# A change to a kernel

A Trainium2 kernel in Tile for eight cores. Each change is traced through the code before it is run; then its result is given, and at the end why.

## The inputs

From the reference program:

~~~python
D_MODEL = 1024
BATCH = 1
SEQ = 512
DEPTH = 2
GRID_W = 64
CTX_LEN = 256
HEAD_DIM = 64
GQA_Q_HEADS = 8
GQA_KV_HEADS = 2
GQA_GROUP = GQA_Q_HEADS // GQA_KV_HEADS
DIFF_HEADS = 4
DIFF_V_DIM = 2 * HEAD_DIM
CONV_CH = 512
CONV_WIDTH = 31
D_FF = -(-8 * D_MODEL // (3 * 256)) * 256
Q_BLOCK = 128
ROPE_THETA = 10000.0
EPS = 1e-6
ATTN_SCALE = HEAD_DIM ** -0.5
GQA_Q_W = GQA_Q_HEADS * HEAD_DIM
GQA_KV_W = GQA_KV_HEADS * HEAD_DIM
DIFF_QK_W = DIFF_HEADS * 2 * HEAD_DIM
DIFF_V_W = DIFF_HEADS * DIFF_V_DIM
CONV_IN_W = 2 * CONV_CH
IN_WIDTHS = (GQA_Q_W, GQA_KV_W, GQA_KV_W, DIFF_QK_W, DIFF_QK_W, DIFF_V_W, CONV_IN_W)
D_IN = sum(IN_WIDTHS)
IN_OFFSETS = tuple(int(v) for v in np.cumsum(IN_WIDTHS)[:-1])
N_BRANCH = 3
kernel_name = "hybrid_gqa_diffattn_conformer_prefix_dit"
~~~

The reference program's inputs, by name, type and shape, before any split over the cores:

~~~text
x: bfloat16 [1, 512, 1024]
c: bfloat16 [1, 1024]
ctx: bfloat16 [1, 256, 1024]
c_ctx: bfloat16 [1024]
w_mod: bfloat16 [2, 1024, 6144]
b_mod: bfloat16 [2, 6144]
g_norm1: bfloat16 [2, 1024]
w_in: bfloat16 [2, 1024, 3328]
w_gate: bfloat16 [2, 1024, 3072]
b_gate: bfloat16 [2, 3072]
g_q_gqa: bfloat16 [2, 64]
g_k_gqa: bfloat16 [2, 64]
g_q_diff: bfloat16 [2, 64]
g_k_diff: bfloat16 [2, 64]
lambda_q1: bfloat16 [2, 64]
lambda_k1: bfloat16 [2, 64]
lambda_q2: bfloat16 [2, 64]
lambda_k2: bfloat16 [2, 64]
g_subln: bfloat16 [2, 128]
w_dw: bfloat16 [2, 31, 512]
b_dw: bfloat16 [2, 512]
g_conv_ln: bfloat16 [2, 512]
b_conv_ln: bfloat16 [2, 512]
w_a: bfloat16 [2, 512, 1024]
w_b: bfloat16 [2, 512, 1024]
w_c: bfloat16 [2, 512, 1024]
w_out: bfloat16 [2, 1024, 1024]
g_norm2: bfloat16 [2, 1024]
w_ffn_in: bfloat16 [2, 1024, 5632]
w_ffn_out: bfloat16 [2, 2816, 1024]
~~~

## The kernel

This version passes the check below. Parts that the changes do not touch are left out, as marked.

~~~python
import math
import ml_dtypes
import numpy as np
from concourse import bass, mybir
AF = mybir.ActivationFunctionType
ALU = mybir.AluOpType
AX = mybir.AxisListType
BF = mybir.dt.bfloat16
F32 = mybir.dt.float32
I32 = mybir.dt.int32
FR = mybir.dt.float32r
G8 = [list(range(8))]
# ... lines 13 to 15 left out
NT = 768
CT = 256
# ... lines 18 to 46 left out
class Kernel:
    def __init__(self, tc, ins, outs):
        self.tc, self.nc, self.ins, self.out = tc, tc.nc, ins, outs[0]
        self.cm = None
        self.recent = []
    def open_block(self, name, sems, bufs, skip=0):
# ... lines 53 to 55 left out
        self.cm = self.tc.collective(
            replica_groups=G8, shared_outs=[t[:] for t in self.r.values()], sems=sems + skip, stream=name
        )
        self.cc = self.cm.__enter__()
        self.free = list(self.cc.sems)[skip:]
# ... lines 61 to 63 left out
    def send(self, *transfers):
        sem = self.free.pop(0)
# ... lines 66 to 69 left out
    def load(self, out, in_, pace=None):
        nc = self.nc
        if pace is not None:
            if len(self.recent) >= pace:
                nc.sync.keepalive_nop([nc.sync.lower_ap(self.recent[-pace])])
            self.recent.append(out)
        nc.sync.dma_start(out=out, in_=in_)
    def fence(self, ap):
        self.nc.sync.keepalive_nop([self.nc.sync.lower_ap(ap)])
    def psA(self):
        return self.pA.tile([128, 2, 512], F32, name="psA", tag="A")
    def psS(self):
        return self.pS.tile([128, 512], F32, name="psS", tag="S")
    def psT(self):
        return self.pS.tile([128, 1024], BF, name="psT", tag="S")
    def rsqrt(self, v, n, eps):
        y = self.sb.tile([128, n], F32, name="rs_y", tag=f"rs_y{n}", bufs=3)
        x = self.sb.tile([128, n], F32, name="rs_x", tag=f"rs_x{n}", bufs=3)
        self.nc.gpsimd.tensor_scalar(out=x[:], in0=v, scalar1=eps, scalar2=None, op0=ALU.add)
        self.nc.gpsimd.tensor_tensor(out=y[:], in0=x[:], in1=self.mhalf[:, 0:n], op=ALU.pow)
# ... lines 90 to 125 stand in the diff
                self.ffn_phase(1)
    def open_b0(self):
        sb = self.sb
        b = {f"sr{c}": (sb, [128, 8, 2], F32, {"tag": f"sr{c}"}) for c in range(3)}
        b.update({f"hT{c}": (self.ph, [128, 8, CT], FR, {}) for c in range(3)})
        self.open_block("b0", 6, b, skip=40)
    def open_attn(self, l):
        sb = self.sb
        lat = l == 1
        chunks = (1, 2) if lat else (0, 1, 2)
        b = {}
        if not lat:
            b["csr0"] = (sb, [128, 8, 4], F32, {"tag": "csr0"})
        b["csr1"] = (sb, [128, 8, 8], F32, {"tag": "csr1"})
        for c in chunks:
            b[f"og{c}"] = (sb, [128, 4, CT], BF, {"tag": f"og{c}"})
            b[f"od{c}"] = (sb, [128, 8, 128], BF, {"tag": f"od{c}"})
            b[f"oc{c}"] = (sb, [128, 4, CT], BF, {"tag": f"oc{c}"})
        self.open_block(f"at{l}", (len(chunks) * 3 + (1 if lat else 2)), b)
    def open_ffn(self, l):
        sb, ph = self.sb, self.ph
        chunks = (1, 2) if l else (0, 1, 2)
        b = {}
        for c in chunks:
            b[f"m{c}"] = (ph, [128, 8, CT], BF, {"tag": f"hT{c}_0"})
            b[f"sr{c}"] = (sb, [128, 8, 2], F32, {"tag": f"sr{c}"})
            b[f"h{c}"] = (ph, [128, 8, CT], BF, {"tag": f"hT{c}_1"})
        for c in chunks[:2]:
            b[f"f{c}"] = (ph, [128, 8, 2, CT], BF, {"tag": "hr", "bufs": 2})
            b[f"fb{c}"] = (ph, [128, 6, CT], BF, {"tag": "hrb", "bufs": 2})
        n = len(chunks) * 3 + 2
# ... lines 157 to 161 left out
    def open_next(self):
        sb, ph = self.sb, self.ph
        b = {"f2": (ph, [128, 8, 2, CT], BF, {"tag": "hr", "bufs": 2}), "fb2": (ph, [128, 6, CT], BF, {"tag": "hrb", "bufs": 2})}
        for c in range(3):
            b[f"sr{c}"] = (sb, [128, 8, 2], F32, {"tag": f"sr{c}"})
            b[f"hT{c}"] = (ph, [128, 8, CT], BF, {"tag": f"hT{c}_0"})
        self.open_block("nx", 7, b)
    def setup(self):
        nc, sb, ins = self.nc, self.sb, self.ins
# ... lines 171 to 177 left out
        W = self.W = [{}, {}]
# ... lines 179 to 183 left out
        cin = self.ph.tile([16, 128], BF, name="cin")
        load(cin[0:8, :], ins["c"][0].rearrange("(k p) -> k p", p=128))
        load(cin[8:16, :], ins["c_ctx"].rearrange("(k p) -> k p", p=128))
# ... lines 187 to 192 left out
        self.wmod(0, [0, 1])
# ... lines 194 to 198 left out
        self.onesr = sb.tile([128, 128], FR, name="onesr")
        nc.vector.tensor_copy(self.onesr[:], onesf[:, 64:192])
        self.half = sb.tile([128, 2, 128], FR, name="half")
        nc.vector.tensor_copy(self.half[:, 1], onesf[:, 0:128])
        nc.vector.memset(onesf[:, 0:64], 1.0)
        nc.vector.memset(onesf[:, 128:192], 0.0)
        nc.vector.tensor_copy(self.half[:, 0], onesf[:, 64:192])
# ... lines 206 to 213 left out
        nc.scalar.activation(out=cth[:], in_=cin[:], func=AF.Tanh, scale=0.5)
        nc.vector.scalar_tensor_tensor(out=cth[:], in0=cth[:], scalar=1.0, in1=cin[:], op0=ALU.add, op1=ALU.mult)
# ... lines 216 to 228 left out
        self.vec = sb.tile([128, 90], F32, name="vec")
        nc.vector.tensor_copy(self.vec[:, 0:16], pv[:, 0:16])
        self.xf = sb.tile([128, NT], F32, name="xf")
        for c in range(3):
            px = self.psT()
            for b in range(2):
                nc.tensor.transpose(px[:, b * 128 : (b + 1) * 128], xin[:, 2 * c + b, :], self.idb[:])
            nc.vector.tensor_copy(self.xf[:, c * CT : (c + 1) * CT], px[:, 0:CT])
        self.mod = [sb.tile([128, 6, 2], F32, name=f"mod{l}") for l in range(2)]
        self.aa = [sb.tile([128, 2, 2], F32, name=f"aa{l}") for l in range(2)]
        self.gtm = [sb.tile([128, 2, 2], F32, name=f"gtm{l}") for l in range(2)]
    def setup2(self):
# ... lines 241 to 247 stand in the diff
            cs = slice(64 * h, 64 * h + 64)
            load(vrow2[6:8, cs], ins["b_dw"][:, :])
            load(vrow2[8:10, cs], ins["g_conv_ln"][:, :])
            load(vrow2[10:12, cs], ins["b_conv_ln"][:, :])
            load(vrow2[12:74, cs], ins["w_dw"].rearrange("l t c -> (l t) c"))
        gsub = self.ph.tile([128, 2, 128], BF, name="gsub")
        load(gsub[:], ins["g_subln"][:, :].partition_broadcast(128))
        lamt = self.ph.tile([128, 4, 2, 64], BF, name="lamt")
        for i, nm in enumerate(("lambda_q1", "lambda_k1", "lambda_q2", "lambda_k2")):
            load(lamt[:, i], ins[nm][:, :].partition_broadcast(128))
        self.idr = sb.tile([128, 128], FR, name="idr")
        nc.vector.tensor_copy(self.idr[:], self.idf[:])
        self.k0 = sb.tile([64, NT], FR, name="k0")
        self.q0 = sb.tile([64, NT], FR, name="q0")
        self.kd = sb.tile([128, NT], FR, name="kd")
        self.qd = sb.tile([128, 384], FR, name="qd")
# ... lines 264 to 272 left out
        nc.vector.tensor_copy(self.vec[:, 16:90], pv[:, 0:74])
        wh = sb.tile([128, 62], F32, name="wh")
        nc.vector.tensor_scalar_mul(out=wh[:], in0=self.vec[:, 28:90], scalar1=0.5)
        id2 = sb.tile([128, 64], F32, name="id2")
        nc.vector.tensor_tensor(out=id2[:], in0=self.idf[:, 0:64], in1=self.idf[:, 64:128], op=ALU.add)
        self.wh, self.id2 = wh, id2
        self.hb = sb.tile([128, 6], F32, name="hb")
        nc.vector.tensor_scalar_mul(out=self.hb[:], in0=self.vec[:, 16:22], scalar1=0.5)
        self.lnh = sb.tile([128, 4], F32, name="lnh")
        nc.vector.tensor_scalar_mul(out=self.lnh[:], in0=self.vec[:, 24:28], scalar1=0.5)
        self.gsubs, self.nlam = [], []
        for l in range(2):
# ... lines 285 to 287 left out
            self.gsubs.append(gsl)
# ... lines 289 to 292 left out
            nc.vector.tensor_reduce(out=ld[:], in_=lp[:], axis=AX.X, op=ALU.add)
# ... lines 294 to 296 left out
            nc.vector.tensor_scalar(out=nl[:], in0=nl[:], scalar1=-lam_init, scalar2=None, op0=ALU.add)
            self.nlam.append(nl)
        self.wd = [self.build_wd(0)]
    def wmod(self, l, qs):
        W = self.W[l].setdefault("mod", {})
        src = self.ins["w_mod"][l].rearrange("(k p) (q n) -> q p k n", p=128, q=6)
        for q in qs:
            W[q] = self.ph.tile([128, 8, 128], BF, name=f"wmod{l}_{q}", tag="wst", bufs=4 if l == 0 and q < 2 else 3)
            self.load(W[q][:], src[q][:, :, bass.ds(self.spid * 128, 128)], pace=3)
# ... lines 306 to 322 left out
    def weights0(self):
        nc, w, ph = self.nc, self.W[0], self.ph
        w["qkv"] = ph.tile([128, 8, 448], FR, name="wqkv0")
        w["dq"] = ph.tile([128, 8, 128], FR, name="wdq0")
        w["cv"] = ph.tile([128, 8, 128], FR, name="wcv0")
        w["g"] = ph.tile([128, 3, 8, 128], FR, name="wg0")
        c = self.win_cols(0)
        def via(dst, *srcs):
            st = ph.tile([128, 8, 128], BF, name="wst", tag="wst", bufs=4)
            o = 0
            for s in srcs:
                n = s.shape[-1]
                self.load(st[:, :, o : o + n], s, pace=3)
                o += n
            nc.scalar.copy(dst, st[:, :, 0:o])
        q = w["qkv"]
        via(q[:, :, 0:128], c["gq"], c["gk"])
        via(q[:, :, 128:256], c["dk"])
        via(w["dq"][:], c["dq"])
        via(q[:, :, 256:320], c["gv"])
        via(q[:, :, 320:448], c["dv"])
        self.later = lambda: (
            via(w["cv"][:], c["ca"], c["cg"]),
            [via(w["g"][:, i], s) for i, s in enumerate(self.gate_cols(0))],
        )
    def weights1(self):
        w, ph = self.W[1], self.ph
        w["qkv"] = ph.tile([128, 8, 448], BF, name="wqkv1")
        w["dq"] = ph.tile([128, 8, 128], BF, name="wdq1")
        w["cv"] = ph.tile([128, 8, 128], BF, name="wcv1")
        w["g"] = ph.tile([128, 3, 8, 128], BF, name="wg1")
        c = self.win_cols(1)
        o = 0
        for nm in ("gq", "gk", "dk", "gv", "dv"):
            n = c[nm].shape[-1]
            self.load(w["qkv"][:, :, o : o + n], c[nm], pace=3)
            o += n
        self.load(w["dq"][:], c["dq"], pace=3)
        self.load(w["cv"][:, :, 0:64], c["ca"], pace=3)
        self.load(w["cv"][:, :, 64:128], c["cg"], pace=3)
        for i, s in enumerate(self.gate_cols(1)):
            self.load(w["g"][:, i], s, pace=3)
    def weights2(self, l):
        w, ins = self.W[l], self.ins
# ... lines 367 to 376 left out
    def weights3(self, l):
        w, ins = self.W[l], self.ins
        fin = ins["w_ffn_in"][l].rearrange("(k p) n -> p k n", p=128)
        w["fi"] = self.ph.tile([128, 8, 2, FS], BF, name=f"wfi{l}", tag="wfi")
        self.load(w["fi"][:, :, 0, :], fin[:, :, bass.ds(self.spid * FS, FS)], pace=3)
        self.load(w["fi"][:, :, 1, :], fin[:, :, bass.ds(self.spid * FS + FF, FS)], pace=3)
        w["fo"] = self.ph.tile([128, 8, 2, 128], BF, name=f"wfo{l}", tag="wfo")
        w["fo2"] = self.ph.tile([128, 6, 128], BF, name=f"wfo2{l}", tag="wfo2")
        srci = ins["w_ffn_out"][l].rearrange("(R i) n -> i R n", R=8)
        for k in range(2):
            self.load(w["fo"][:, :, k, :], srci[k * 128 : (k + 1) * 128], pace=3)
        srcr = ins["w_ffn_out"][l].rearrange("(R i) n -> R i n", R=8)
        for a in range(6):
            self.load(w["fo2"][:, a, :], srcr[:, 256 + a * 16 : 272 + a * 16, :], pace=3)
    def tables(self, l):
        nc, sb, ph = self.nc, self.sb, self.ph
        rr = ph.tile([128, 6, 128], F32, name="rr", tag="hrb", bufs=2)
        gg = ph.tile([128, 2, 4, 64], F32, name="gg", tag="hrb", bufs=2)
        gb = ph.tile([128, 4, 64], BF, name="gb", tag="gb")
        rt, rtd = rr[:, 0:4, :], rr[:, 4:6, :]
        for i, nm in enumerate(("g_q_gqa", "g_k_gqa", "g_k_diff", "g_q_diff")):
            self.load(gb[:, i], self.ins[nm][l : l + 1, :].partition_broadcast(128))
        self.load(rt, self.rope_d.rearrange("(b p) n -> p b n", p=128))
        src = self.rope_d.rearrange("(c r p) n -> p c r n", r=2, p=128)
        for c in range(2):
            self.load(rtd[:, c : c + 1, :], src[:, c, bass.ds(self.spid % 2, 1), :])
        gs, gsw = gg[:, 0], gg[:, 1]
        for i in range(4):
            nc.vector.tensor_scalar_mul(out=gs[:, i], in0=gb[:, i], scalar1=0.125 if i in (0, 3) else 1.0)
        gv = gs.rearrange("p i (a h f) -> p (i a) h f", h=2, f=16)
        gw = gsw.rearrange("p i (a h f) -> p (i a) h f", h=2, f=16)
        for h in range(2):
            nc.vector.tensor_copy(gw[:, :, h, :], gv[:, :, 1 - h, :])
        CG = sb.tile([128, 2, 10, 64], F32, name=f"CG{l}", tag="CG")
# ... lines 411 to 417 stand in the diff
                for hd, ty in enumerate(tys):
                    nc.vector.tensor_tensor(
                        out=Tv[:, :, hd, :], in0=tab, in1=g[:, ty, :].unsqueeze(1).to_broadcast([128, 2, 64]), op=ALU.mult
                    )
                nc.vector.tensor_tensor(
                    out=T[:, c, 8:10, :],
                    in0=rtd[:, c, o : o + 64].unsqueeze(1).to_broadcast([128, 2, 64]),
# ... lines 425 to 430 stand in the diff
        nc.vector.tensor_copy(GC[:, 8:10, :], gs[:, 3, :].unsqueeze(1).to_broadcast([128, 2, 64]))
        self.CG, self.SG, self.GC = CG, SG, GC
    def build_wd(self, l):
        wd = self.sb.tile([128, 31, 64], BF, name=f"wd{l}", tag="wd")
        self.nc.vector.tensor_tensor(
            out=wd[:],
            in0=self.id2[:].unsqueeze(1).to_broadcast([128, 31, 64]),
            in1=self.wh[:, l * 31 : (l + 1) * 31].unsqueeze(2).to_broadcast([128, 31, 64]),
            op=ALU.mult,
        )
        return wd
    def mods(self, l, qs):
        nc = self.nc
        q0, n = qs[0], len(qs)
        pm = self.psS()
        for i, q in enumerate(qs):
            for k in range(8):
                nc.tensor.matmul(
                    pm[:, 4 * i : 4 * i + 4], lhsT=self.W[l]["mod"][q][:, k, :], rhs=self.cT[:, k, :], start=(k == 0), stop=(k == 7)
                )
        m = self.mod[l]
        mv = m[:, q0 : q0 + n, :]
        pv = pm[:, 0 : 4 * n].rearrange("p (q v s) -> p q v s", v=2, s=2)
        nc.vector.tensor_tensor(
            out=mv, in0=pv[:, :, 0, :], in1=self.vec[:, l * 6 + q0 : l * 6 + q0 + n].unsqueeze(2).to_broadcast([128, n, 2]), op=ALU.add
        )
        nc.vector.tensor_tensor(out=mv, in0=pv[:, :, 1, :], in1=mv, op=ALU.add)
        if 1 in qs:
            self.scale_col(l, 0)
        if 4 in qs:
            self.scale_col(l, 1)
        if 5 in qs:
            for i, q in ((0, 2), (1, 5)):
                nc.vector.tensor_scalar_mul(out=self.gtm[l][:, i, :], in0=m[:, q, :], scalar1=0.5)
    def scale_col(self, l, i):
        nc = self.nc
        nc.vector.tensor_scalar(
# ... lines 468 to 470 left out
            scalar2=self.vec[:, 12 + 2 * i + l : 13 + 2 * i + l],
            op0=ALU.add,
            op1=ALU.mult,
        )
    def norm_a(self, i, c, key):
        nc, sb = self.nc, self.sb
        xs = self.xf[:, c * CT : (c + 1) * CT]
        sq = sb.tile([128, CT], BF, name="sq", tag="sq", bufs=2)
        nc.scalar.activation(out=sq[:], in_=xs, func=AF.Square, scale=1.0 / 32)
        ps = self.psS()
        for b in range(2):
            nc.tensor.matmul(ps[:, b : b + 1], lhsT=sq[:, b * 128 : (b + 1) * 128], rhs=self.onesb[:], start=True, stop=True)
        st = sb.tile([128, 2], F32, name="st", tag="st", bufs=3)
        nc.vector.tensor_copy(st[:], ps[:, 0:2])
        self.send((self.r[key][:], st[:], "R p f -> S p R f", None))
    def norm_b(self, l, i, c, key, dst):
        nc, sb = self.nc, self.sb
        s = 1 if c == 0 else 0
        xs = self.xf[:, c * CT : (c + 1) * CT]
        ss = sb.tile([128, 2], F32, name="ss", tag="ss", bufs=3)
        nc.vector.tensor_reduce(out=ss[:], in_=self.r[key][:].rearrange("p r b -> p b r"), axis=AX.X, op=ALU.add)
        rs = self.rsqrt(ss[:], 2, EPS)
        dg = sb.tile([128, 2, 128], FR, name="dg", tag="dg", bufs=2)
        for b in range(2):
            nc.vector.tensor_scalar(out=dg[:, b], in0=self.idf[:], scalar1=rs[:, b : b + 1], scalar2=None, op0=ALU.mult)
        pb = self.psS()
        nc.tensor.matmul(pb[:, 0:CT], lhsT=self.onesr[:], rhs=dg[:].rearrange("p b t -> p (b t)"), start=True, stop=True)
        hf = sb.tile([128, CT], F32, name="hf", tag="hf")
        nc.vector.scalar_tensor_tensor(
            out=hf[:], in0=xs, scalar=self.aa[l][:, i, s : s + 1], in1=pb[:, 0:CT], op0=ALU.mult, op1=ALU.mult
        )
        wide = l == 0 and i == 0
# ... lines 503 to 509 stand in the diff
            lt = lambda k: hT[:, k, b * 128 : (b + 1) * 128]
            for k in range(8):
                nc.tensor.matmul(
                    ps[:, 0, b * 256 : (b + 1) * 256], lhsT=lt(k), rhs=w["qkv"][:, k, 0:256], start=(k == 0), stop=(k == 7)
                )
            for k in range(8):
                nc.tensor.matmul(
                    ps[:, 1, 128 + b * 192 : 320 + b * 192], lhsT=lt(k), rhs=w["qkv"][:, k, 256:448], start=(k == 0), stop=(k == 7)
                )
        n = 8
        if queries:
            n = 10
            if l == 0:
                hq = ph.tile([128, 8, 128], FR, name="hq", tag="hq")
                nc.scalar.copy(hq[:], hT[:, :, bass.ds(self.apar * 128, 128)])
            for k in range(8):
                nc.tensor.matmul(
                    ps[:, 1, 0:128],
                    lhsT=hq[:, k, :] if l == 0 else hT[:, k, bass.ds(self.par * 128, 128)],
                    rhs=w["dq"][:, k, :],
# ... lines 530 to 535 stand in the diff
        sc = ph.tile([128, 3, 640], F32, name="sc", tag="hr", bufs=2)
        nc.scalar.activation(out=sc[:, 0, 0 : n * 64], in_=pq, func=AF.Square, scale=0.125)
        ss = sb.tile([128, n], F32, name="qss", tag=f"qss{n}", bufs=2)
        nc.vector.tensor_reduce(out=ss[:], in_=d3(sc[:, 0, 0 : n * 64]), axis=AX.X, op=ALU.add)
        rs = self.rsqrt(ss[:], n, EPS)
        xn = sc[:, 0, 0 : n * 64]
        nc.vector.tensor_tensor(out=d3(xn), in0=d3(pq), in1=rs[:].unsqueeze(2).to_broadcast([128, n, 64]), op=ALU.mult)
# ... lines 543 to 549 stand in the diff
        parts = [m1]
        if c:
            v = lambda a: a.rearrange("p (g h f) -> p g h f", h=2, f=16)
            sg = self.SG[:, c - 1].rearrange("p n d -> p (n d)")
            for h in range(2):
                nc.vector.tensor_tensor(
                    out=v(t2[:, 0 : n * 64])[:, :, h, :],
                    in0=v(xn)[:, :, 1 - h, :],
                    in1=v(sg[:, 0 : n * 64])[:, :, h, :],
# ... lines 559 to 564 stand in the diff
        for src, dst in blocks:
            for j, m in enumerate(parts):
                nc.tensor.matmul(
# ... lines 568 to 578 stand in the diff
        for k in range(8):
            nc.tensor.matmul(ps[:, 0:CT], lhsT=w["cv"][:, k, :], rhs=hT[:, k, :], start=(k == 0), stop=(k == 7))
        tg = sb.tile([64, CT], F32, name="cvt", tag="cvt")
        nc.scalar.activation(out=tg[:], in_=ps[64:128, 0:CT], func=AF.Tanh, scale=0.5)
        u = self.uc if c == 0 else self.ul
        o = 15 + (0 if c == 0 else (c - 1) * CT)
        for h in range(2):
            nc.vector.scalar_tensor_tensor(
                out=u[64 * h : 64 * h + 64, o : o + CT], in0=tg[:], scalar=1.0, in1=ps[0:64, 0:CT], op0=ALU.add, op1=ALU.mult
            )
    def conv_a(self, l, lat):
        nc, sb = self.nc, self.sb
        u = self.ul if lat else self.uc
# ... lines 592 to 598 stand in the diff
                if t >= 31:
# ... lines 600 to 614 stand in the diff
            for b in range(nb):
                o = (v * nb + b) * 2
                nc.tensor.matmul(pst[:, o : o + 2], lhsT=y[:, v, b * 128 : (b + 1) * 128], rhs=self.mask2[:], start=True, stop=True)
        n = 2 * nb
        st = sb.tile([128, 2 * n], F32, name="cst", tag="cst", bufs=2)
        nc.vector.tensor_scalar_mul(out=st[:], in0=pst[:, 0 : 2 * n], scalar1=1.0 / 512)
        self.send((self.r[f"csr{int(lat)}"][:], st[:], "R p f -> S p R f", None))
        return y
    def conv_b(self, l, lat, y):
        nc, sb = self.nc, self.sb
        hs = 256 if lat else 128
        nb = hs // 128
        n = 2 * nb
        sr = self.r[f"csr{int(lat)}"]
        ss = sb.tile([128, 2, n], F32, name="css", tag="css", bufs=2)
        nc.vector.tensor_reduce(
            out=ss[:].rearrange("p v n -> p (v n)"), in_=sr[:].rearrange("p r n -> p n r"), axis=AX.X, op=ALU.add
        )
        var = sb.tile([128, n], F32, name="cvar", tag="cvar", bufs=2)
        nc.vector.tensor_tensor(out=var[:], in0=ss[:, 0], in1=ss[:, 0], op=ALU.mult)
        nc.vector.tensor_tensor(out=var[:], in0=ss[:, 1], in1=var[:], op=ALU.subtract)
        nc.vector.tensor_scalar(out=var[:], in0=var[:], scalar1=0.0, scalar2=None, op0=ALU.max)
# ... lines 637 to 643 stand in the diff
                nc.vector.tensor_scalar(out=dg[:, (j % 2) * nb + j // 2], in0=self.idf[:], scalar1=sc[:, j : j + 1], scalar2=None, op0=ALU.mult)
            for h in range(2):
                nc.tensor.matmul(
                    pb[:, v, 0:hs],
                    lhsT=self.half[:, h],
                    rhs=dg[:, h * nb : (h + 1) * nb].rearrange("p b t -> p (b t)"),
                    start=(h == 0),
                    stop=(h == 1),
                )
        z = sb.tile([128, hs], F32, name="cz", tag="cz")
        nc.vector.tensor_tensor(out=z[:], in0=y[:, 0], in1=pb[:, 0, 0:hs], op=ALU.mult)
        nc.vector.tensor_tensor(out=z[:], in0=z[:], in1=pb[:, 1, 0:hs], op=ALU.subtract)
        nc.vector.tensor_scalar(
            out=z[:], in0=z[:], scalar1=self.lnh[:, l : l + 1], scalar2=self.lnh[:, 2 + l : 3 + l], op0=ALU.mult, op1=ALU.add
        )
        th = sb.tile([128, hs], F32, name="cth2", tag="cth2")
        nc.scalar.activation(out=th[:], in_=z[:], func=AF.Tanh)
        o = sb.tile([128, hs], BF, name="co", tag="co", bufs=2)
        nc.vector.scalar_tensor_tensor(out=o[:], in0=th[:], scalar=1.0, in1=z[:], op0=ALU.add, op1=ALU.mult)
# ... lines 663 to 669 left out
    def score(self, q, k, nkey, p):
        nc, sb = self.nc, self.sb
        ps = self.psA()
        pf = ps[:].rearrange("p a b -> p (a b)")
# ... lines 674 to 679 left out
        nc.scalar.activation(out=p, in_=pf[:, 0:nkey], func=AF.Exp, bias=mx[:], accum_out=sm[:])
# ... lines 681 to 683 left out
    def flip(self, p, nk):
        nc, sb = self.nc, self.sb
# ... lines 686 to 691 left out
        nc.scalar.copy(pT[:, h : 2 * h], pt[:, h : 2 * h])
        return pT
    def gqa_a(self, l, c, b):
        nc, sb = self.nc, self.sb
# ... lines 696 to 698 left out
        r = self.score(self.q0[:, t0 : t0 + 128], self.k0, n, p[:, 0:n])
        nc.vector.tensor_scalar(out=p[:, 0:n], in0=p[:, 0:n], scalar1=r[:], scalar2=None, op0=ALU.mult)
        return p
    def gqa_b(self, l, c, b, p):
        nc, sb = self.nc, self.sb
        nk = 2 if c == 0 else 6
        pT = self.flip(p, nk)
        if b == 0:
            self.pog = self.psS()
# ... lines 708 to 710 left out
        if b == 1:
            ogs = sb.tile([64, CT], BF, name="ogs", tag="ogs", bufs=2)
            nc.scalar.copy(ogs[:], self.pog[0:64, 0:CT])
            self.send((self.r[f"og{c}"][:], ogs[:], "R (a b) f -> S (R b) a f", {"a": 4}))
    def diff_a(self, l, c):
        nc, sb = self.nc, self.sb
# ... lines 717 to 719 left out
        for m in range(2):
            rows = slice(64 * m, 64 * m + 64)
            r.append(self.score(self.qd[rows, c * 128 : (c + 1) * 128], self.kd[rows], n, pp[:, m, 0:n]))
# ... lines 723 to 725 left out
        nc.vector.scalar_tensor_tensor(
            out=p[:, 0:n], in0=pp[:, 0, 0:n], scalar=r[0][:], in1=pp[:, 1, 0:n], op0=ALU.mult, op1=ALU.add
        )
        return p
    def diff_b(self, l, c, p):
        nc, sb = self.nc, self.sb
        nk = 2 if c == 0 else 6
        pT = self.flip(p, nk)
        po = self.psS()
# ... lines 735 to 738 left out
        nc.scalar.activation(out=sq[:], in_=po[:, 0:128], func=AF.Square, scale=1.0 / math.sqrt(128.0), accum_out=ss[:])
        rs = self.rsqrt(ss[:], 1, EPS)
        db = sb.tile([128, 128], BF, name="db", tag="db", bufs=2)
        nc.vector.scalar_tensor_tensor(out=db[:], in0=po[:, 0:128], scalar=rs[:], in1=self.gsubs[l][:], op0=ALU.mult, op1=ALU.mult)
        pt = self.psT()
        nc.tensor.transpose(pt[:, 0:128], db[:], self.idb[:])
        ods = sb.tile([128, 128], BF, name="ods", tag="ods", bufs=2)
        nc.scalar.copy(ods[:], pt[:, 0:128])
        self.send((self.r[f"od{c}"][:], ods[:], "R p f -> S p R f", None))
    def attention(self, l):
        chunks = (1, 2) if l else (0, 1, 2)
        units = []
        for c in chunks:
# ... lines 752 to 780 stand in the diff
            ("w_a", self.ro[f"og{c}"][:]),
            ("w_b", self.ro[f"od{c}"][:].rearrange("p (h r) t -> p h (r t)", r=2)),
            ("w_c", self.ro[f"oc{c}"][:]),
        )
        for q, (nm, src) in enumerate(srcs):
            ps = self.psS()
            for k in range(4):
                nc.tensor.matmul(ps[:, 0:CT], lhsT=w[nm][:, k, :], rhs=src[:, k, :], start=(k == 0), stop=(k == 3))
            nc.vector.scalar_tensor_tensor(
                out=tg[:, q], in0=tg[:, q, :], scalar=1.0, in1=ps[:, 0:CT], op0=ALU.add, op1=ALU.mult
            )
        nc.vector.tensor_tensor(out=tg[:, 0], in0=tg[:, 0], in1=tg[:, 1], op=ALU.add)
        mg = sb.tile([128, CT], BF, name="mg", tag="mg", bufs=2)
        nc.vector.tensor_tensor(out=mg[:], in0=tg[:, 0], in1=tg[:, 2], op=ALU.add)
        self.send((self.r[f"m{c}"][:], mg[:], "R p f -> S p R f", None))
    def out_proj(self, l, c):
        nc, w = self.nc, self.W[l]
        mr = self.r[f"m{c}"]
        ps = self.psS()
        for k in range(8):
            nc.tensor.matmul(ps[:, 0:CT], lhsT=w["out"][:, k, :], rhs=mr[:, k, :], start=(k == 0), stop=(k == 7))
        self.residual(l, 0, c, ps)
        self.norm_a(1, c, f"sr{c}")
    def residual(self, l, i, c, ps):
# ... lines 805 to 807 left out
        nc.vector.scalar_tensor_tensor(
            out=xs, in0=ps[:, 0:CT], scalar=self.gtm[l][:, i, s : s + 1], in1=xs, op0=ALU.mult, op1=ALU.add
        )
    def ffn_in(self, l, c, hT):
        nc, sb, w = self.nc, self.sb, self.W[l]
        hid = sb.tile([128, 3, CT], BF, name="hid", tag="hid", bufs=2)
        for j in range(3):
            n = 128 if j < 2 else 96
            ps = self.psS()[:].rearrange("p (g t) -> p g t", g=2)
            for g in range(2):
                for k in range(8):
                    nc.tensor.matmul(
                        ps[0:n, g, :], lhsT=w["fi"][:, k, g, j * 128 : j * 128 + n], rhs=hT[:, k, :], start=(k == 0), stop=(k == 7)
                    )
            th = self.ph.tile([128, CT], F32, name="fth", tag="fth")
            nc.scalar.activation(out=th[0:n], in_=ps[0:n, 0, :], func=AF.Tanh, scale=0.5)
            s = self.ph.tile([128, CT], F32, name="fs", tag="fs", bufs=2)
            nc.vector.scalar_tensor_tensor(out=s[0:n], in0=th[0:n], scalar=1.0, in1=ps[0:n, 0, :], op0=ALU.add, op1=ALU.mult)
            nc.vector.tensor_tensor(out=hid[0:n, j], in0=s[0:n], in1=ps[0:n, 1, :], op=ALU.mult)
# ... lines 827 to 834 left out
    def ffn_out(self, l, c, hr, hr2):
        nc, w = self.nc, self.W[l]
        ps = self.psS()
        n = 0
        for r in range(8):
            for k in range(2):
                nc.tensor.matmul(ps[:, 0:CT], lhsT=w["fo"][:, r, k, :], rhs=hr[:, r, k, :], start=(n == 0), stop=False)
                n += 1
        for a in range(6):
            nc.tensor.matmul(ps[:, 0:CT], lhsT=w["fo2"][:, a, :], rhs=hr2[:, a, :], start=False, stop=(a == 5))
        self.residual(l, 1, c, ps)
    def finish(self, c):
        nc, sb = self.nc, self.sb
        xb = sb.tile([128, CT], BF, name="xb", tag="sq", bufs=2)
        nc.scalar.copy(xb[:], self.xf[:, c * CT : (c + 1) * CT])
        pt = self.psT()
        for b in range(2):
            nc.tensor.transpose(pt[:, b * 128 : (b + 1) * 128], xb[:, b * 128 : (b + 1) * 128], self.idb[:])
        xo = sb.tile([128, 2, 128], BF, name="xo", tag="mg", bufs=2)
        nc.vector.tensor_copy(xo[:].rearrange("p b f -> p (b f)"), pt[:, 0:CT])
        xr = self.r[f"x{c}"]
        self.send((xr[:], xo[:], "R p b f -> S p R b f", None))
        for b in range(2):
            t0 = (c - 1) * CT + b * 128
# ... lines 859 to 873 stand in the diff
        self.open_ffn(l)
        for c in chunks:
            self.merge(l, c)
# ... lines 877 to 882 stand in the diff
            self.weights2(1)
# ... lines 884 to 906 stand in the diff
~~~

## The check

Each version is built for the chip and then run in the instruction-level simulator with its race detector on. The run must end, and the outputs must be finite and agree with the reference within bounds. A version can fail by a data race, a semaphore race, a deadlock, NaN or inf, wrong values, a read of memory that it has not written, or a refusal by the build. The simulator fills memory that was never written with NaN and refuses most reads of bytes that still belong to an earlier tile. Tile gives a tile its slot at its first write; tiles of one tag take their slots in the order in which the code first writes them, while other ready work may be reordered; a deadlock over slots is found when the kernel is built.

## Change 1, to the kernel above

~~~diff
--- before.py
+++ after.py
@@ -90,36 +90,33 @@
         return y
     def run(self):
         tc = self.tc
-        E = mybir.EngineType
         with (
             tc.sbuf_pool(name="sb", bufs=1) as self.sb,
             tc.psum_pool(name="pA", bufs=2) as self.pA,
             tc.psum_pool(name="pS", bufs=4) as self.pS,
-            tc.manual_schedule(engines={E.Pool, E.SP}),
+            tc.manual_schedule(),
         ):
             with tc.sbuf_pool(name="p0", bufs=1) as self.ph:
-                with tc.manual_schedule():
-                    self.setup()
-                    self.open_b0()
-                    for c in range(3):
-                        self.norm_a(0, c, f"sr{c}")
-                    self.mods(0, [0, 1])
-                    self.weights0()
-                    for c in range(3):
-                        self.norm_b(0, 0, c, f"sr{c}", f"hT{c}")
+                self.setup()
+                self.open_b0()
+                for c in range(3):
+                    self.norm_a(0, c, f"sr{c}")
+                self.mods(0, [0, 1])
+                self.weights0()
+                for c in range(3):
+                    self.norm_b(0, 0, c, f"sr{c}", f"hT{c}")
                 self.setup2()
                 self.project(0)
-                self.fence(self.hlast)
+                self.attention(0)
             with tc.sbuf_pool(name="p1", bufs=1, reuse_waits="tile") as self.ph:
                 self.recent = []
                 self.weights2(0)
                 self.wmod(0, [2, 3, 4, 5])
                 self.weights3(0)
+                self.wmod(1, range(6))
+                self.weights1()
                 self.mods(0, [2, 3])
                 self.mods(0, [4, 5])
-                self.wmod(1, range(6))
-                self.weights1()
-                self.attention(0)
                 self.ffn_phase(0)
                 self.project(1)
                 self.attention(1)
@@ -241,7 +238,7 @@
         nc, sb, ins = self.nc, self.sb, self.ins
         pid = self.spid
         load = self.load
-        self.tables(0)
+        list(self.tables(0))
         vrow2 = self.ph.tile([74, 128], BF, name="vrow2")
         load(vrow2[0:6, :], ins["b_gate"].rearrange("l (q n) -> (l q) n", q=3)[:, bass.ds(pid * 128, 128)])
         for h in range(2):
@@ -411,7 +408,7 @@
         SG = sb.tile([128, 2, 10, 64], F32, name=f"SG{l}", tag="SG")
         GC = sb.tile([128, 10, 64], F32, name=f"GC{l}", tag="GC")
         tys = (0, 1, 2, 2)
-        for T, o, g in ((CG, 0, gs), (SG, 64, gsw)):
+        def half(T, o, g):
             for c in range(2):
                 tab = rt[:, 2 * c : 2 * c + 2, o : o + 64]
                 Tv = T[:, c, 0:8, :].rearrange("p (b h) d -> p b h d", b=2)
@@ -425,6 +422,8 @@
                     in1=g[:, 3, :].unsqueeze(1).to_broadcast([128, 2, 64]),
                     op=ALU.mult,
                 )
+        yield half(CG, 0, gs)
+        yield half(SG, 64, gsw)
         Gv = GC[:, 0:8, :].rearrange("p (b h) d -> p b h d", b=2)
         for hd, ty in enumerate(tys):
             nc.vector.tensor_copy(Gv[:, :, hd, :], gs[:, ty, :].unsqueeze(1).to_broadcast([128, 2, 64]))
@@ -503,7 +502,7 @@
         ho = sb.tile([128, CT], FR if wide else BF, name="ho", tag="ho", bufs=2)
         nc.vector.tensor_scalar(out=ho[:], in0=hf[:], scalar1=self.mod[l][:, 3 * i, s : s + 1], scalar2=None, op0=ALU.add)
         self.send((self.r[dst][:], ho[:], "R p f -> S p R f", None))
-    def qkv(self, l, c, hT, queries):
+    def qkv_mm(self, l, c, hT, queries):
         nc, sb, ph, w = self.nc, self.sb, self.ph, self.W[l]
         ps = self.psA()
         for b in range(2):
@@ -530,6 +529,9 @@
                     start=(k == 0),
                     stop=(k == 7),
                 )
+        return ps, n
+    def qkv_post(self, l, c, ps, n):
+        nc, sb, ph = self.nc, self.sb, self.ph
         pf = ps[:].rearrange("p a b -> p (a b)")
         pq = pf[:, 0 : n * 64]
         d3 = lambda a: a.rearrange("p (n d) -> p n d", d=64)
@@ -543,7 +545,7 @@
         pv = ps[:, 1, 128:512].rearrange("p (b v) -> p b v", b=2)
         nc.scalar.copy(self.vg[:, 2 * c : 2 * c + 2, 0:64], pv[:, :, 0:64])
         nc.scalar.copy(self.vd[:, 2 * c : 2 * c + 2, 0:128], pv[:, :, 64:192])
-        mm = ph.tile([128, 2, 640], FR, name="mm", tag="mm")
+        mm = ph.tile([128, 2, 640], FR, name="mm", tag="mm", bufs=2)
         m1, t2 = mm[:, 0], mm[:, 1]
         tab = self.GC[:] if c == 0 else self.CG[:, c - 1]
         nc.vector.tensor_tensor(out=d3(m1[:, 0 : n * 64]), in0=d3(xn), in1=tab[:, 0:n, :], op=ALU.mult)
@@ -559,6 +561,9 @@
                     op=ALU.mult,
                 )
             parts.append(t2)
+        return parts
+    def qkv_tr(self, l, c, parts, queries):
+        nc = self.nc
         pt = self.psA()
         blocks = [(0, 0), (256, 128), (128, 256), (384, 384)] + ([(512, 512)] if queries else [])
         ptf = pt[:].rearrange("p a b -> p (a b)")
@@ -568,11 +573,11 @@
                     ptf[:, dst : dst + 128], lhsT=m[:, src : src + 128], rhs=self.idr[:], start=(j == 0), stop=(j == len(parts) - 1)
                 )
         tok = slice(c * CT, (c + 1) * CT)
-        nc.vector.tensor_copy(self.kd[:, tok], ptf[:, 256:512])
+        nc.scalar.copy(self.kd[:, tok], ptf[:, 256:512])
         nc.scalar.copy(self.k0[:, tok], ptf[64:128, 0:256])
         if queries:
             nc.scalar.copy(self.qd[:, c * 128 : (c + 1) * 128], ptf[:, 512:640])
-            nc.vector.tensor_copy(self.q0[:, tok], ptf[0:64, 0:256])
+            nc.scalar.copy(self.q0[:, tok], ptf[0:64, 0:256])
     def conv_in(self, l, c, hT):
         nc, sb, w = self.nc, self.sb, self.W[l]
         ps = self.psS()
@@ -592,7 +597,7 @@
         hs = 256 if lat else 128
         nb = hs // 128
         wd = self.wd[l]
-        ps = self.psA()
+        ps = [self.psS(), self.psS()]
         for tt in range(16):
             for r in range(2):
                 t = 2 * tt + r
@@ -600,15 +605,15 @@
                     continue
                 for h in range(2):
                     nc.tensor.matmul(
-                        ps[64 * h : 64 * h + 64, r, 0:hs],
+                        ps[r][64 * h : 64 * h + 64, 0:hs],
                         lhsT=wd[64 * r : 64 * r + 64, t, :],
                         rhs=u[64 * r : 64 * r + 64, h * hs + t : h * hs + t + hs],
                         start=(tt == 0),
                         stop=(t >= 29),
                     )
         y = sb.tile([128, 2, hs], F32, name="cy", tag=f"cy{int(lat)}")
-        nc.scalar.activation(out=y[:, 0], in_=ps[:, 0, 0:hs], func=AF.Identity, bias=self.vec[:, 22 + l : 23 + l])
-        nc.vector.tensor_tensor(out=y[:, 0], in0=y[:, 0], in1=ps[:, 1, 0:hs], op=ALU.add)
+        nc.scalar.activation(out=y[:, 0], in_=ps[0][:, 0:hs], func=AF.Identity, bias=self.vec[:, 22 + l : 23 + l])
+        nc.vector.tensor_tensor(out=y[:, 0], in0=y[:, 0], in1=ps[1][:, 0:hs], op=ALU.add)
         nc.scalar.activation(out=y[:, 1], in_=y[:, 0], func=AF.Square)
         pst = self.psS()
         for v in range(2):
@@ -637,7 +642,7 @@
         rs = self.rsqrt(var[:], n, EPS)
         rm = sb.tile([128, n], F32, name="crm", tag="crm", bufs=2)
         nc.vector.tensor_tensor(out=rm[:], in0=ss[:, 0], in1=rs[:], op=ALU.mult)
-        pb = self.psA()
+        pb = self.psS()[:].rearrange("p (v t) -> p v t", v=2)
         for v, sc in enumerate((rs, rm)):
             dg = sb.tile([128, 4, 128], FR, name="cdg", tag="cdg")
             for j in range(n):
@@ -752,29 +757,33 @@
             for b in range(2):
                 units.append((lambda c=c, b=b: self.gqa_a(l, c, b), lambda p, c=c, b=b: self.gqa_b(l, c, b, p)))
             units.append((lambda c=c: self.diff_a(l, c), lambda p, c=c: self.diff_b(l, c, p)))
-        self.open_attn(l)
-        y0 = None if l else self.conv_a(l, False)
-        y1 = self.conv_a(l, True)
+        fill = [f for f in self.fillers]
+        late = []
         p = units[0][0]()
         for i, u in enumerate(units):
             nxt = units[i + 1][0]() if i + 1 < len(units) else None
+            if i == 0:
+                late.append(lambda y=self.conv_a(l, True): self.conv_b(l, True, y))
+                if not l:
+                    late.insert(0, lambda: self.conv_b(l, False, self.y0))
+            elif fill and c:
+                fill.pop(0)()
             u[1](p)
             p = nxt
-            if i == 2:
-                if not l:
-                    self.conv_b(l, False, y0)
-                self.conv_b(l, True, y1)
-    def gates(self, l, c, hT):
-        nc, sb, w = self.nc, self.sb, self.W[l]
-        tg = sb.tile([128, 3, CT], F32, name=f"tg{c}", tag=f"tg{c}")
-        for q in range(3):
-            ps = self.psS()
-            for k in range(8):
-                nc.tensor.matmul(ps[:, 0:CT], lhsT=w["g"][:, q, k, :], rhs=hT[:, k, :], start=(k == 0), stop=(k == 7))
-            nc.scalar.activation(
-                out=tg[:, q, :], in_=ps[:, 0:CT], func=AF.Tanh, scale=0.5, bias=self.hb[:, l * 3 + q : l * 3 + q + 1]
-            )
-        return tg
+            if i >= 2 and late:
+                late.pop(0)()
+        for f in fill:
+            f()
+    def gate(self, l, c, q, hT):
+        nc, w = self.nc, self.W[l]
+        if q == 0:
+            self.tg[c] = self.sb.tile([128, 3, CT], F32, name=f"tg{c}", tag=f"tg{c}")
+        ps = self.psS()
+        for k in range(8):
+            nc.tensor.matmul(ps[:, 0:CT], lhsT=w["g"][:, q, k, :], rhs=hT[:, k, :], start=(k == 0), stop=(k == 7))
+        nc.scalar.activation(
+            out=self.tg[c][:, q, :], in_=ps[:, 0:CT], func=AF.Tanh, scale=0.5, bias=self.hb[:, l * 3 + q : l * 3 + q + 1]
+        )
     def merge(self, l, c):
         nc, sb, w, tg = self.nc, self.sb, self.W[l], self.tg[c]
         srcs = (
@@ -859,15 +868,39 @@
             nc.sync.dma_start(out=self.out[0, t0 : t0 + 128, :].rearrange("p (r f) -> p r f", r=8), in_=xr[:, :, b, :])
     def project(self, l):
         hT = {c: self.r[f"hT{c}"] for c in range(3)}
-        self.hlast = hT[2][:]
+        self.tg = {}
         if l == 0:
             self.later()
-        for c in range(3):
-            skip = l == 1 and c == 0
-            self.qkv(l, c, hT[c], not skip)
-            if not skip:
-                self.conv_in(l, c, hT[c])
-        self.tg = {c: self.gates(l, c, hT[c]) for c in ((1, 2) if l else (0, 1, 2))}
+        q = lambda c: not (l == 1 and c == 0)
+        post = {}
+        def mm(c):
+            ps, n = self.qkv_mm(l, c, hT[c], q(c))
+            post[c] = self.qkv_post(l, c, ps, n)
+        tr = lambda c: self.qkv_tr(l, c, post[c], q(c))
+        cin = lambda c: self.conv_in(l, c, hT[c])
+        gate = lambda c, i: self.gate(l, c, i, hT[c])
+        mm(0)
+        mm(1)
+        if l == 0:
+            cin(0)
+        tr(0)
+        cin(1)
+        gate(1 if l else 0, 0)
+        tr(1)
+        mm(2)
+        self.open_attn(l)
+        if l == 0:
+            gate(0, 1)
+            gate(0, 2)
+            cin(2)
+            self.y0 = self.conv_a(l, False)
+        else:
+            gate(1, 1)
+            gate(1, 2)
+            cin(2)
+        tr(2)
+        rest = [(2, i) for i in range(3)] if l else [(c, i) for c in (1, 2) for i in range(3)]
+        self.fillers = [lambda c=c, i=i: gate(c, i) for c, i in rest]
     def ffn_phase(self, l):
         chunks = (1, 2) if l else (0, 1, 2)
         self.ro = self.r
@@ -877,6 +910,7 @@
         if l == 0:
             self.mods(1, [0, 1, 2])
             self.mods(1, [3, 4, 5])
+            self.wd.append(self.build_wd(1))
         for c in chunks:
             self.out_proj(l, c)
         if l == 0:
@@ -884,23 +918,26 @@
         hid, f = {}, {}
         for c in chunks:
             self.norm_b(l, 1, c, f"sr{c}", f"h{c}")
+        tab = self.tables(1) if l == 0 else iter(())
         for c in chunks:
             hid[c] = self.ffn_in(l, c, self.r[f"h{c}"])
             if c == 2 and l == 0:
                 self.open_next()
             f[c] = self.ffn_send(c, hid[c])
-        if l == 0:
-            self.tables(1)
-            self.wd.append(self.build_wd(1))
+            if c < 2:
+                next(tab, None)
         for c in chunks:
             self.ffn_out(l, c, *f[c])
             if l == 0:
                 self.norm_a(0, c, f"sr{c}")
+                if c == 1:
+                    self.norm_b(1, 0, 0, "sr0", "hT0")
             else:
                 self.finish(c)
         if l == 0:
             self.weights3(1)
-            for c in chunks:
+            for c in (1, 2):
                 self.norm_b(1, 0, c, f"sr{c}", f"hT{c}")
+            list(tab)
         else:
             self.close_block()
~~~

### Trace

1. Hunks in order.
- `run`: `tc.manual_schedule()` now covers the whole run on every engine, instead of Pool and SP only. `attention(0)` moves into pool p0, the fence goes, and `wmod(1)`/`weights1` move ahead of `mods(0)`.
- `setup2` and `tables`: `tables` becomes a generator with two yields. It keeps `rr` and `gg` on tag "hrb", bufs 2.
- `qkv` splits into `qkv_mm`, `qkv_post` and `qkv_tr`. `mm` gets bufs=2, and two copies move to ACT.
- `conv_a` and `conv_b`: psA becomes psS tiles.
- `attention`: units, fillers and late conv_b calls. `gates` becomes `gate`.
- `project`: new interleave, with `open_attn` inside.
- `ffn_phase`: `build_wd(1)` moves up. `next(tab, None)` runs inside the ffn_in loop for c = 0, 1. `norm_b(1,0,0)` moves into the ffn_out loop. `list(tab)` comes last.

2. Schedule. Before, DVE, ACT and PE work from `setup2` on could be reordered by the scheduler. After, `tc.manual_schedule()` without an engine list holds them in code order, as the earlier inner use did for setup. From here on each compute engine runs its instructions as written, so any slot wait on DVE blocks everything behind it there.

3. `wmod` order: can SP block for ever? Tag "wst" has 3 slots in p1. W0_2, W0_3, W0_4 load; W0_5 waits for the reads of W0_2 in `mods(0,[2,3])`, whose two weights are loaded. `wmod(1)` q=0..2 wait for `mods(0,...)`. q=3 waits for `mods(1,[0,1,2])`, which follows merge on PE. Merge needs `weights2(0)`, loaded earlier on SP, and `weights3(0)` is also ahead. `weights1` behind it is first needed in `project(1)`. Each wait is met by an earlier-enabled instruction.

4. PSUM A in `project(0)`: mm(0) takes A0 and mm(1) A1. tr(0) takes A0 after `qkv_post(0)` has read it, tr(1) takes A1, and mm(2) takes A0 after the ACT copies of tr(0). tr(2) takes A1 after the copies of tr(1). Each release is issued before its requester's dependants. `mm` has two slots; the third, for c=2, waits for the tr(0) matmuls, earlier on PE. `sc` with two slots rotates likewise. No cycle.

5. Operands. `nc.scalar.copy(self.kd[:, tok], ptf[:, 256:512])` is ACT reading PSUM and writing SBUF, allowed by the Trainium skill's PSUM page. In `conv_a` each parity r now has its own psS bank, and h=0/1 land on partitions 0-63 and 64-127, different quadrants, so their starts do not clear each other. In `conv_b`, `pb` holds v=0 and v=1 in one bank, 256 columns each. v=0's group ends before v=1's start clears bits (not data), so the values stand.

6. Attention names. `self.y0` is set in `project(0)` before the late lambda runs. `y=self.conv_a(l, True)` is evaluated at i=0 as a default. `c` after the loop is 2, so `elif fill and c` is true. For layer 0, six fillers meet seven units after i=0, so all run; `tg` exists from the q=0 call. For layer 1, `wd[1]` is appended in `ffn_phase(0)`. These names are all written before use.

7. `tables(1)` under `ffn_phase(0)`. Does the earlier position fit tag "hrb"?
- `open_ffn(0)` has `for c in chunks[:2]`: `b[f"fb{c}"] = (ph, [128, 6, CT], BF, {"tag": "hrb", "bufs": 2})`. So fb0 and fb1 are the tag's two tiles in that block.
- Loop trip c=0: `ffn_in(0)`, `f[0] = self.ffn_send(0, ...)`, then `next(tab, None)`. This starts the generator: `rr` and `gg`, both "hrb", then the `rr` loads on SP, `gs` muls into `gg` on DVE, the `gw` copies, and `half(CG, 0, gs)` on DVE.
- Trip c=1 runs `ffn_in(1)` and its send; trip c=2 runs `ffn_in(2)`, `open_next` (fb2 on "hrb") and its send. Only then come `ffn_out(0)`, `ffn_out(1)` and `ffn_out(2)`.

8. Who releases the slots? The printed reader of `hr2` is `ffn_out`: `rhs=hr2[:, a, :]`. The body of `ffn_send` (lines 827 to 834) is left out; its return pair enters `ffn_out` as an 8x2 and a 6-wide buffer, matching f and fb. So fb0 is released after `ffn_out(0)` and fb1 after `ffn_out(1)`.

9. Follow the wait. With fb0 and fb1 holding both slots since `open_ffn`, `rr` takes fb0's slot after `ffn_out(0)`, and `gg` takes fb1's after `ffn_out(1)`. The first write of `gg` is `nc.vector.tensor_scalar_mul(out=gs[:, i], ...)` on DVE. It stands ahead of `ffn_in(1)`'s DVE work in code order:
- DVE: the `gs` mul waits for `ffn_out(1)`.
- `ffn_out(1)` needs chunk 1's exchanged hidden data, from `hid[1]`.
- `hid[1]` is written by `nc.vector.tensor_tensor(out=hid[0:n, j], ...)` in `ffn_in(1)`, behind the `gs` mul on DVE.
That is a cycle.

10. Could fb1 get its slot only at the sends? `open_block`'s details are partly left out. Suppose fb0 is first written at `ffn_send(0)` and fb1 at `ffn_send(1)`. Then `rr` gets the free slot and `gg` waits for fb0, hence for `ffn_out(0)`. PE must first pass `ffn_in(1)` and `ffn_in(2)`: six psS tiles against four buffers, each freed by DVE reads of `ps[0:n, 1, :]` behind the blocked `gs` mul. PE halts at the fifth tile, before `ffn_out(0)`. The cycle exists in both readings.

11. Did the former place avoid this? `self.tables(1)` stood after all `ffn_in` and sends, so the `ffn_in` DVE work of every chunk lay ahead of `gg`, and DVE was not held in code order. fb2 in `open_next` also waited for `ffn_out(0)`. The change removes both conditions.

12. Remaining ffn moves, briefly. `norm_b(1,0,0)` comes after `norm_a(0,0)` and uses `mod[1]`, written by `mods(1,...)`. `list(tab)` sets `self.CG/SG/GC` before `project(1)`. `build_wd(1)` reuses tag "wd" after conv reads in `attention(0)`. These are sound; the p0 space total cannot be formed from the printed lines.

13. Weighing. The slot cycle on "hrb" holds on every schedule that keeps DVE in code order, and is met when the kernel is built. The residual doubt is the exact meaning of `manual_schedule()`: if DVE could still move the table work back, the slots would come free. No other fault has a closing line. The forecast is a deadlock over slots between `gg`, fb1 (or fb0) and the DVE work of `ffn_in(1)`.

Verdict before the run: it deadlocks (chance of passing: 12 in 100).

### Result

The version deadlocked.

~~~text
concourse.bass_interp.DeadlockException: Deadlock detected!
Tile rr_1835 (needed by I-1842, InstDMACopy from kernel.py::76) is waiting for a slot of tag 'hrb' of pool 'p1' (bufs=2); all of that tag's slots are held by r_ff0_fb0_1498, r_ff0_fb1_1500.
Tile fth_1904 (needed by I-1905, InstActivation from kernel.py::832) is waiting for a slot of tag 'fth' (without tag= or offset=, a tile's tag is its name) of pool 'p1' (bufs=1); all of that tag's slots are held by fth_1882.
Tile psS_1967 (needed by I-1968, InstMatmult from kernel.py::828) is waiting for a slot of tag 'S' of pool 'pS' (bufs=4); all of that tag's slots are held by psS_1865, psS_1887, psS_1909, psS_1945.
If the tiles on a line above must be live at the same time, raise bufs= for their tag or give some of them another tag.
Core 0, ins I-1843, InstDMACopy from kernel.py::76 deadlocked waiting for instruction I-1842, InstDMACopy from kernel.py::76 to start in instruction I-1843
Core 0, ins I-1844, InstDMACopy from kernel.py::76 deadlocked waiting for instruction I-1843, InstDMACopy from kernel.py::76 to start in instruction I-1844
Core 0, ins I-1845, InstTensorScalarPtr from kernel.py::402 deadlocked waiting for instruction I-1842, InstDMACopy from kernel.py::76 to start in instruction I-1845
Core 0, ins I-1846, InstTensorScalarPtr from kernel.py::402 deadlocked waiting for instruction I-1845, InstTensorScalarPtr from kernel.py::402 to start in instruction I-1846
Core 0, ins I-1846, InstTensorScalarPtr from kernel.py::402 deadlocked waiting for instruction I-1842, InstDMACopy from kernel.py::76 to start in instruction I-1846
Core 0, ins I-1847, InstTensorScalarPtr from kernel.py::402 deadlocked waiting for instruction I-1846, InstTensorScalarPtr from kernel.py::402 to start in instruction I-1847
Core 0, ins I-1849, InstTensorCopy from kernel.py::406 d
~~~

## Trying a fix

Step 9 found it: `rr_1835` waits on "hrb", held by fb0 and fb1; I-1845, the DVE `gs` multiply, waits behind I-1842; `fth_1904` and `psS_1967` stall likewise. Tag "mm", idle until `qkv_post`, supplies two slots without added space. The message is cut.

~~~diff
--- before.py
+++ after.py
@@ -388,6 +388,6 @@
     def tables(self, l):
         nc, sb, ph = self.nc, self.sb, self.ph
-        rr = ph.tile([128, 6, 128], F32, name="rr", tag="hrb", bufs=2)
-        gg = ph.tile([128, 2, 4, 64], F32, name="gg", tag="hrb", bufs=2)
+        rr = ph.tile([128, 6, 128], F32, name="rr", tag="mm", bufs=2)
+        gg = ph.tile([128, 2, 4, 64], F32, name="gg", tag="mm", bufs=2)
         gb = ph.tile([128, 4, 64], BF, name="gb", tag="gb")
         rt, rtd = rr[:, 0:4, :], rr[:, 4:6, :]
~~~

`rr` needs 3072 bytes per partition and `gg` 2048, under the 5120 of an "mm" slot, so p1 does not grow. Both are last used by `list(tab)`, before `project(1)`; in p0 `setup2` likewise precedes `project(0)`. The early table work then never waits for fb0 or fb1. The remaining risk is a fault hidden behind this one, in the left-out lines or in the new order of `project(1)` and `attention(1)`; the unprinted space totals weigh less. Chance of passing: 77 in 100.

The patched version passed the check.

The run confirms that no slot deadlock remains and that both pools still fit; the patched version was not run on a chip. The patch cures the fault and gives up no part of the change: in `project(1)` the `mm` tiles are written on DVE, after the DVE reads of `rr` and `gg`. In the forecast, "Both are last used by `list(tab)`" is false for `rr` in p1: `half(SG, 64, gsw)` at trip c=1 is its last reader.

## Why change 1 failed

The rule comes from the stated check: tiles of one tag get their slots in the order of their first writes. So `gg` must also wait until `rr` has a slot, which is why the `gs` multiplies, which do not read `rr`, stand still. That closes the circle: on DVE these multiplies stand ahead of the reads in `ffn_in(1)`, without which its psS tiles are not freed, so PE stops inside `ffn_in(2)` and never reaches `ffn_out(0)`, whose reads would free the slot of fb0 for `rr`.

On a chip. The build stops while the instructions are being ordered, so no program exists and nothing reaches a chip.

The trace in hindsight. The forecast before the run was right. Steps 7 to 10 decided it, with the tag, the early generator call and DVE order. Step 9 finds a circle but not the wait that is met first, and step 13 repeats it by naming `gg` where the message names `rr`: the build stops at `rr`, so `ffn_out(0)` is already out of reach, and "Step 9 found it" in the text of the fix says too much. Step 10's supposition that `rr` "gets the free slot" is refuted, since fb0 and fb1 held both; its halt of PE on the psS tiles is confirmed. Step 8 rested on the left-out body of `ffn_send`. Step 6 miscounts: layer 0 has nine units, three for each of three chunks, so eight and not seven come after i=0; the six fillers still all run. The doubt in step 13 over `manual_schedule()` is settled. The patched version passed, so no second fault that the check can see lay behind this one.

To carry over. When a change moves a tile's first write earlier under a manual schedule, list who holds every slot of its tag at that point, and check that their last readers do not sit behind the work that waits for the new tile.
